# A change to a kernel

A Trainium2 kernel in Tile for eight cores. Each change is traced through the code before it is run; then its result is given, and at the end why.

## The inputs

From the reference program:

~~~python
D_MODEL = 1024
BATCH = 1
SEQ = 512
DEPTH = 2
N_MEM = 256
HEAD_DIM = 64
MIX_WIDTH = D_MODEL
MEM_HEADS = 4
MEM_WIDTH = MEM_HEADS * HEAD_DIM
MAIN_WIDTH = MIX_WIDTH - MEM_WIDTH
SB_HEADS = MAIN_WIDTH // HEAD_DIM
CONV_WIDTH = 3
D_FF = -(-8 * D_MODEL // (3 * 256)) * 256
N_A_LAYERS = DEPTH // 2
N_B_LAYERS = DEPTH - N_A_LAYERS
BLOCK_Q = 128
EPS = 1e-6
kernel_name = "shortconv_stickbreaking_yoco_hybrid"
_drawn_inputs = setup_float32
def setup_float32(seed: int = 0) -> dict:
    key = jax.random.key(0)
    ks = jax.random.split(key, 16)
    f32 = jnp.float32
    def nrm(k, shape, fan_in):
        return jax.random.normal(k, shape, f32) * (fan_in ** -0.5)
    def gain(k, shape):
        return jnp.ones(shape, f32) + 0.02 * jax.random.normal(k, shape, f32)
    x = jax.random.normal(ks[0], (BATCH, SEQ, D_MODEL), f32)
    mem = jax.random.normal(ks[1], (BATCH, N_MEM, D_MODEL), f32)
    return {
        "x": x,
        "mem": mem,
        "mix_norm": gain(ks[2], (DEPTH, D_MODEL)),
        "a_in": nrm(ks[3], (N_A_LAYERS, D_MODEL, 3 * MAIN_WIDTH + MEM_WIDTH), D_MODEL),
        "conv_w": nrm(ks[4], (N_A_LAYERS, CONV_WIDTH, MAIN_WIDTH), CONV_WIDTH),
        "b_in": nrm(ks[5], (N_B_LAYERS, D_MODEL, MAIN_WIDTH + MEM_WIDTH), D_MODEL),
        "kv_norm": gain(ks[6], (D_MODEL,)),
        "w_kv_shared": nrm(ks[7], (D_MODEL, 2 * MAIN_WIDTH), D_MODEL),
        "w_mem_kv": nrm(ks[8], (DEPTH, D_MODEL, 2 * MEM_WIDTH), D_MODEL),
        "w_o": nrm(ks[9], (DEPTH, MIX_WIDTH, D_MODEL), MIX_WIDTH),
        "ffn_norm": gain(ks[10], (DEPTH, D_MODEL)),
        "w_gate": nrm(ks[11], (DEPTH, D_MODEL, D_FF), D_MODEL),
        "w_up": nrm(ks[12], (DEPTH, D_MODEL, D_FF), D_MODEL),
        "w_down": nrm(ks[13], (DEPTH, D_FF, D_MODEL), D_FF),
        "mem_norm": gain(ks[14], (D_MODEL,)),
        "final_norm": gain(ks[15], (D_MODEL,)),
    }
def setup_float32(seed=0):
    import zlib
    import numpy as np
    out = dict(_drawn_inputs(seed))
    spreads = {}
    factors = {'kv_norm': 19.279, 'ffn_norm': 3.429, 'mem_norm': 8.0, 'final_norm': 8.218}
    for name, (base, spread) in spreads.items():
        noise = np.random.default_rng([zlib.crc32(name.encode()), seed]).standard_normal(out[name].shape)
        drawn = base * np.exp(spread * noise) if base else spread * noise
        out[name] = __import__('jax').numpy.asarray(drawn.astype(out[name].dtype))
    for name, factor in factors.items():
        out[name] = (out[name] * factor).astype(out[name].dtype)
    return out
def setup_inputs():
    return {k: jnp.asarray(v).astype(jnp.bfloat16) for k, v in setup_float32(0).items()}
~~~

## The kernel

This version passes the check below.

~~~python
import numpy as np
import ml_dtypes
import concourse.bass as bass
from concourse import mybir
F32 = mybir.dt.float32
BF = mybir.dt.bfloat16
HF = mybir.dt.float16
ACT = mybir.ActivationFunctionType
ALU = mybir.AluOpType
AX = mybir.AxisListType
CORES = ("core_a", "core_b", "hbm")
EPS = 1e-6
NSEM = 37
FW = (128, 128, 96)
def input_shard_spec():
    return {
        "x": (None, None, CORES),
        "mem": (None, None, CORES),
        "mix_norm": (None, CORES),
        "kv_norm": (CORES,),
        "ffn_norm": (None, CORES),
        "mem_norm": (CORES,),
        "final_norm": (CORES,),
        "w_o": (None, None, CORES),
        "w_gate": (None, None, CORES),
        "w_up": (None, None, CORES),
        "w_down": (None, None, CORES),
    }
def _consts():
    w = np.zeros((8, 128, 640), np.float32)
    s = np.arange(128)
    for c in range(8):
        par = c % 2
        w[c, :, 0:128] = np.eye(128)
        w[c, :, 128:256] = -(s[:, None] > s[None, :]).astype(np.float32)
        w[c, :, 256:384] = -1.0
        w[c, :, 384:512] = np.where(s[:, None] >= s[None, :], -1e9, 0.0)
        w[c, :, 512:576] = np.where(s[:, None] >= 2 * np.arange(64)[None, :] + par, -1e9, 0.0)
        w[c, :, 576] = 1.0 - par
        w[c, :, 577] = par
        w[c, :, 578:600] = 1.0
    return w.astype(ml_dtypes.bfloat16)
def kview(ap):
    return ap.rearrange("(k p) f -> p k f", p=128)
def kernel(tc, ins, outs):
    nc = tc.nc
    E = mybir.EngineType
    pid = nc.sync.partition_id()
    pidP = nc.tensor.partition_id()
    pidA = nc.scalar.partition_id()
    table = nc.inline_tensor(_consts(), name="ctable")
    with tc.sbuf_pool(name="sb", bufs=1) as sb, tc.psum_pool(name="ps", bufs=1) as pp:
        with tc.manual_schedule(engines={E.PE, E.DVE, E.Activation, E.Pool, E.SP}):
            _body(tc, ins, outs[0], sb, pp, table, pid, pidP, pidA)
def _body(tc, ins, out, sb, pp, table, pid, pidP, pidA):
    nc = tc.nc
    parP = pidP % 2
    PE, DVE, SCA, POOL, SP = nc.tensor, nc.vector, nc.scalar, nc.gpsimd, nc.sync
    mul, add, sub, mx_, mn_ = ALU.mult, ALU.add, ALU.subtract, ALU.max, ALU.min
    def S(shape, dt, name, bufs=1, tag=None):
        return sb.tile(shape, dt, name=name, tag=tag or name, bufs=bufs)
    def P(name, dt=F32, n=512):
        return pp.tile([128, n], dt, name=name, tag="mm", bufs=8)
    def H(h):
        return slice(h * 256, h * 256 + 256)
    def after(inst, dep):
        tc.add_manual_dep(inst.ins, dep.ins.name,
                          mybir.DependencyInfo(mybir.DependencyClass.Sync, mybir.DependencyReason.DATA),
                          reason="load order")
    zer = S([128, 512], BF, "zer")
    DVE.memset(zer[:], 0.0)
    def warm(n, name):
        ps = P("warm_" + name)
        for _ in range(n):
            PE.matmul(ps[:], lhsT=zer[:, 0:128], rhs=zer[:], start=True, stop=True)
    xs = S([128, 4, 128], BF, "xs")
    ms = S([128, 2, 128], BF, "ms")
    ident = S([128, 128], BF, "ident")
    cst = S([128, 448], BF, "cst")
    gr1 = S([3, 128], BF, "gr1")
    gr2 = S([6, 128], BF, "gr2")
    Gb = S([128, 128], BF, "Gb")
    DVE.memset(gr2[:], 0.0)
    onesb = S([128, 1], BF, "onesb")
    DVE.memset(onesb[:], 1.0)
    tab = table[bass.ds(pid, 1)].rearrange("a p f -> (a p) f")
    SCA.dma_start(out=ident[:], in_=table[0, :, 0:128])
    SP.dma_start(out=xs[:], in_=ins["x"][0].rearrange("(j p) d -> p j d", p=128))
    SCA.dma_start(out=gr1[0:2, :], in_=ins["mix_norm"][:, :])
    SCA.dma_start(out=gr1[2:3, :], in_=ins["mem_norm"][:].unsqueeze(0))
    SCA.dma_start(out=gr2[3:6, 0:96], in_=ins["conv_w"][0, :, bass.ds(pidA * 96, 96)])
    SCA.dma_start(out=gr2[1:3, :], in_=ins["ffn_norm"][:, :])
    SCA.dma_start(out=gr2[0:1, :], in_=ins["kv_norm"][:].unsqueeze(0))
    parb = S([128, 2], BF, "parb")
    SCA.dma_start(out=parb[:], in_=table[bass.ds(pidA, 1), :, 576:578].rearrange("a p f -> (a p) f"))
    half_pid = pid // 2
    a_in = kview(ins["a_in"][0])
    wqm0 = S([128, 8, 64], BF, "wqm0")
    wmk = S([128, 8, 2, 64], BF, "wmk")
    wmv = S([128, 8, 2, 64], BF, "wmv")
    wa = [S([128, 8, 96], BF, f"wa{i}") for i in range(3)]
    def load_wa(i):
        return SP.dma_start(out=wa[i][:], in_=a_in[:, :, bass.ds(pid * 96 + 768 * i, 96)])
    def load_wmk(l):
        return SP.dma_start(out=wmk[:, :, l, :], in_=kview(ins["w_mem_kv"][l])[:, :, bass.ds(half_pid * 64, 64)])
    def load_wmv(l):
        return SP.dma_start(out=wmv[:, :, l, :], in_=kview(ins["w_mem_kv"][l])[:, :, bass.ds(half_pid * 64 + 256, 64)])
    load_wa(1)
    SP.dma_start(out=ms[:], in_=ins["mem"][0].rearrange("(j p) d -> p j d", p=128))
    SP.dma_start(out=wqm0[:], in_=a_in[:, :, bass.ds(half_pid * 64 + 2304, 64)])
    wom = [S([64, 4, 128], BF, f"wom{l}") for l in range(2)]
    wo_main0 = S([96, 8, 128], BF, "wo_main0")
    wo1 = S([128, 8, 128], BF, "wo1")
    wg, wu, wd = [], [], []
    def alloc_ffn(l):
        wg.append(S([128, 8, 352], BF, f"wg{l}", tag="wg"))
        wu.append(S([128, 8, 352], BF, f"wu{l}", tag="wu"))
        wd.append((S([128, 8, 2, 128], BF, f"wd{l}_a", tag="wda"), S([96, 8, 128], BF, f"wd{l}_b", tag="wdb")))
    def load_gu(l, kh):
        ks = slice(kh * 4, kh * 4 + 4)
        return (SP.dma_start(out=wg[l][:, ks], in_=kview(ins["w_gate"][l])[:, ks]),
                SP.dma_start(out=wu[l][:, ks], in_=kview(ins["w_up"][l])[:, ks]))
    def load_down(l):
        wdr = ins["w_down"][l].rearrange("(r f) d -> f r d", r=8)
        return [SP.dma_start(out=wd[l][0][:], in_=wdr[0:256].rearrange("(p j) r d -> p r j d", j=2)),
                SP.dma_start(out=wd[l][1][:], in_=wdr[256:352])]
    def ffcols(j):
        return slice(j, 256, 2) if j < 2 else slice(256, 352)
    b_in = kview(ins["b_in"][0])
    wkv = kview(ins["w_kv_shared"][:, :])
    wq = S([128, 8, 192], BF, "wq")
    wk = S([128, 8, 128], BF, "wk")
    wv = S([128, 8, 128], BF, "wv")
    hf = pid * 64 + half_pid * 64
    hs = half_pid * 192 + 128
    xg0t = S([128, 2, 8, 256], HF, "xg0")
    xg0 = [xg0t[:, h] for h in range(2)]
    gg = S([128, 8, 2], F32, "gg")
    mg = S([128, 8, 256], HF, "mg")
    ss0 = S([128, 8, 6], F32, "ss0")
    ym = [S([64, 8, 128], HF, f"ym{h}") for h in range(2)]
    yc = [S([96, 8, 256], HF, f"yc{h}") for h in range(2)]
    xf = [S([128, 8, 256], HF, f"xf{h}") for h in range(2)]
    ssf = [[S([128, 8, 2], F32, f"ssf{l}_{h}") for h in range(2)] for l in range(2)]
    hid = [[S([FW[j], 8, 256], HF, f"hid_{j}{h}") for h in range(2)] for j in range(3)]
    x2gt = S([128, 2, 8, 256], HF, "x2gt")
    x2g = [x2gt[:, h] for h in range(2)]
    ss2 = [S([128, 8, 2], F32, f"ss2{h}") for h in range(2)]
    yat = [S([128, 8, 256], HF, f"yat{h}") for h in range(2)]
    og = [xg0[0], S([128, 8, 128], HF, "og1"), S([128, 8, 128], HF, "og2")]
    sso = [S([128, 8, 2], F32, "sso0"), S([128, 8, 1], F32, "sso1"), S([128, 8, 1], F32, "sso2")]
    shared = [*xg0, gg, mg, ss0, *ym, *yc, *xf, *ssf[0], *ssf[1], *hid[0], *hid[1], *hid[2], *x2g, *ss2, *yat, *sso, *og[1:]]
    def full(t):
        return t if isinstance(t, bass.AP) else t[:]
    hx = S([128, 8], F32, "nhalf")
    POOL.memset(hx[:], -0.5)
    q1 = S([128, 512], HF, "q1")
    with tc.collective(replica_groups=[list(range(8))], shared_outs=[full(t) for t in shared], sems=NSEM) as cc:
        used = [0]
        open_ = {}
        def gather(dst, src, group=None, last=False):
            if group in open_:
                sem, n0, dsts = open_[group]
            else:
                sem, n0, dsts = cc.sems[used[0]], 0, []
                used[0] += 1
            dst = full(dst)
            n0 += cc.remote_dma_broadcast_einops(dst, src, remote_sem=sem, repeat="R p f -> S p R f")
            dsts = dsts + [dst]
            if group is None or last:
                cc.wait_inc(sem, n0, acquire=dsts)
                open_.pop(group, None)
            else:
                open_[group] = (sem, n0, dsts)
        def sumsq(dst, src, tag):
            sq = S([128, 512], BF, "sq_" + tag, bufs=2, tag="sq")
            SCA.activation(sq[:, 0:256], src, ACT.Square)
            def rest():
                ps = P("ssp_" + tag)
                for j in range(2):
                    PE.matmul(ps[:, j:j + 1], lhsT=sq[:, j * 128:(j + 1) * 128], rhs=one, start=True, stop=True)
                sl_ = S([128, 2], F32, "ssl" + tag)
                p = DVE.tensor_copy(sl_[:], ps[:, 0:2])
                gather(dst, sl_[:])
                return p
            return rest
        def mean_sq(gss, n, tag):
            t = S([128, 8], F32, "rs_" + tag, bufs=2, tag="rs")
            DVE.reduce_sum(t[:, 0:n], gss.rearrange("p r n -> p n r"), axis=AX.X)
            t2 = S([128, 8], F32, "rs2_" + tag, bufs=2, tag="rs2")
            DVE.tensor_scalar(t2[:, 0:n], t[:, 0:n], 1.0 / 1024.0, EPS, op0=mul, op1=add)
            return t2
        def rstd(dst, gss, n, tag, dst32=None):
            t2 = mean_sq(gss, n, tag)
            POOL.tensor_tensor(dst, t2[:, 0:n], hx[:, 0:n], op=ALU.pow)
            if dst32 is not None:
                POOL.tensor_tensor(dst32, t2[:, 0:n], hx[:, 0:n], op=ALU.pow)
        def bcast_ps(r, n, tag):
            ps = P("bc_" + tag)
            for j in range(n):
                PE.matmul(ps[:, j * 128:(j + 1) * 128], lhsT=r[:, j:j + 1].to_broadcast([128, 128]),
                          rhs=identh[:], start=True, stop=True)
            return ps
        def bcast(dst, r, n, tag, dve=False):
            ps = bcast_ps(r, n, tag)
            if dve:
                DVE.tensor_copy(dst, ps[:, 0:n * 128])
            else:
                SCA.activation(dst, ps[:, 0:n * 128], ACT.Copy)
        SCA.preload_act_table_set("exp_and_others")
        warm(7, "a")
        gc1p = P("gc1p", BF, 1024)
        PE.transpose(gc1p[:, 0:3], gr1[:], ident[0:3, 0:3])
        xps = [P(f"xps{h}", BF, 1024) for h in range(2)]
        for j in range(4):
            PE.transpose(xps[j // 2][:, (j % 2) * 128:(j % 2 + 1) * 128], xs[:, j, :], ident[:])
        gc1 = S([128, 3], F32, "gc1")
        DVE.tensor_copy(gc1[:], gc1p[:, 0:3])
        xT_g = S([128, 512], HF, "xT_g")
        negT, neg1, maskF, maskS = cst[:, 0:128], cst[:, 128:256], cst[:, 256:384], cst[:, 384:448]
        one = onesb[:]
        p = DVE.tensor_scalar(xT_g[:, H(0)], xps[0][:, 0:256], gc1[:, 0:1], None, op0=mul)
        gather(xg0[0], xT_g[:, H(0)])
        after(load_wa(2), p)
        load_wa(0)
        load_wmk(0)
        warm(2, "a2")
        sq0 = S([128, 512], BF, "sq_x", bufs=2, tag="sq")
        for h in range(2):
            SCA.activation(sq0[:, H(h)], xps[h][:, 0:256], ACT.Square)
        mps = P("mps", BF, 1024)
        for j in range(2):
            PE.transpose(mps[:, j * 128:(j + 1) * 128], ms[:, j, :], ident[:])
        mT_g = S([128, 256], HF, "mT_g")
        DVE.tensor_scalar(mT_g[:], mps[:, 0:256], gc1[:, 2:3], None, op0=mul)
        sqm = S([128, 512], BF, "sq_m", bufs=2, tag="sq")
        SCA.activation(sqm[:, 0:256], mps[:, 0:256], ACT.Square)
        warm(5, "a3")
        ssp = P("ssp0")
        for j in range(6):
            src = sq0[:, j * 128:(j + 1) * 128] if j < 4 else sqm[:, (j - 4) * 128:(j - 3) * 128]
            PE.matmul(ssp[:, j:j + 1], lhsT=src, rhs=one, start=True, stop=True)
        ssl0 = S([128, 6], F32, "ssl0")
        p = DVE.tensor_copy(ssl0[:], ssp[:, 0:6])
        gather(ss0, ssl0[:])
        gather(mg, mT_g[:])
        p = DVE.tensor_scalar(xT_g[:, H(1)], xps[1][:, 0:256], gc1[:, 0:1], None, op0=mul)
        gather(xg0[1], xT_g[:, H(1)])
        after(load_wmv(0), p)
        SP.dma_start(out=cst[:, 0:448], in_=tab[:, 128:576])
        SP.dma_start(out=wo_main0[:], in_=ins["w_o"][0, 0:768, :].rearrange("(r p) d -> p r d", p=96))
        SP.dma_start(out=wom[0][:], in_=ins["w_o"][0, 768:1024, :].rearrange("(h p) d -> p h d", p=64))
        load_wmk(1)
        alloc_ffn(0)
        xT = S([128, 512], F32, "xT", bufs=2, tag="xres")
        for h in range(2):
            DVE.tensor_copy(xT[:, H(h)], xps[h][:, 0:256])
        identh = S([128, 128], HF, "identh")
        DVE.tensor_copy(identh[:], ident[:])
        par = S([128, 2], F32, "par")
        DVE.tensor_copy(par[:], parb[:])
        par8 = S([128, 2], F32, "par8")
        DVE.tensor_scalar(par8[:], par[:], 0.125, None, op0=mul)
        gc2 = S([128, 6], F32, "gc2")
        g_ffn = [gc2[:, 1:2], gc2[:, 2:3]]
        dg = S([96, 3, 96], HF, "dg")
        xTgf = S([128, 512], F32, "xTgf", tag="xgf")
        cu = S([96, 514], HF, "cu")
        DVE.memset(cu[:, 0:2], 0.0)
        def second_gains():
            ps = P("gc2p", BF, 1024)
            PE.transpose(ps[:, 0:6], gr2[:], ident[0:6, 0:6])
            DVE.tensor_copy(gc2[:], ps[:, 0:6])
            ggl = S([128, 2], F32, "ggl")
            DVE.tensor_copy(ggl[:, 0:1], gc1[:, 1:2])
            DVE.tensor_copy(ggl[:, 1:2], gc2[:, 0:1])
            gather(gg, ggl[:])
        class MemAttn:
            def __init__(s, l):
                s.l, s.st = l, [{}, {}]
            def q(s, i, w, xt):
                ps = s.st[i]["qps"] = P(f"qm{s.l}{i}")
                for k in range(8):
                    PE.matmul(ps[0:64, 0:128], lhsT=w(k), rhs=xt[:, i, k, bass.ds(parP * 128, 128)], start=k == 0, stop=k == 7)
            def select(s, i, r, dve=False):
                n = f"{s.l}{i}"
                q = s.st[i]["q"] = S([64, 128], HF, "qsel" + n, tag=f"qsel{i}")
                if dve:
                    DVE.tensor_copy(q[:], s.st[i]["qps"][0:64, 0:128])
                else:
                    SCA.activation(q[:], s.st[i]["qps"][0:64, 0:128], ACT.Copy)
                t = S([128, 1], F32, "sct" + n)
                sc = s.st[i]["sc"] = S([128, 1], F32, "sc" + n)
                DVE.tensor_scalar(t[:], r[:, 2 * i:2 * i + 1], par8[:, 0:1], None, op0=mul)
                DVE.scalar_tensor_tensor(sc[:], r[:, 2 * i + 1:2 * i + 2], par8[:, 1:2], t[:], op0=mul, op1=add)
            def scores(s, i, kT):
                n = f"{s.l}{i}"
                sp = s.st[i]["s"] = P("msc" + n)
                PE.matmul(sp[:, 0:256], lhsT=s.st[i]["q"][:], rhs=kT[:], start=True, stop=True)
                mx = S([128, 1], F32, "mx" + n)
                DVE.reduce_max(mx[:], sp[:, 0:256], axis=AX.X)
                nb = s.st[i]["nb"] = S([128, 1], F32, "nb" + n)
                DVE.scalar_tensor_tensor(nb[:], mx[:], -1.0, s.st[i]["sc"][:], op0=mul, op1=mul)
            def exps(s, i):
                n = f"{s.l}{i}"
                pe = s.st[i]["pe"] = S([128, 256], F32, "pe" + n, tag=f"pe{i}")
                sm = s.st[i]["sm"] = S([128, 1], F32, "sm" + n)
                SCA.activation(pe[:], s.st[i]["s"][:, 0:256], ACT.Exp, bias=s.st[i]["nb"][:], scale=s.st[i]["sc"][:], accum_out=sm[:])
            def norm(s, i):
                n = f"{s.l}{i}"
                rc = S([128, 1], F32, "rc" + n)
                DVE.reciprocal(rc[:], s.st[i]["sm"][:])
                pn = s.st[i]["pn"] = S([128, 256], HF, "pn" + n, tag=f"pn{i}")
                DVE.tensor_scalar(pn[:], s.st[i]["pe"][:], rc[:], None, op0=mul)
            def transp(s, i, act=False):
                n = f"{s.l}{i}"
                pt = P("pt" + n, HF, 1024)
                for kt in range(2):
                    PE.transpose(pt[:, kt * 128:(kt + 1) * 128], s.st[i]["pn"][:, kt * 128:(kt + 1) * 128], identh[:])
                pT = s.st[i]["pT"] = S([128, 256], HF, "pT" + n, tag=f"pT{i}")
                if act:
                    SCA.activation(pT[:], pt[:, 0:256], ACT.Copy)
                else:
                    DVE.tensor_copy(pT[:], pt[:, 0:256])
            def out(s, i, v, act=False):
                n = f"{s.l}{i}"
                yo = P("yo" + n)
                for kt in range(2):
                    PE.matmul(yo[0:64, 0:128], lhsT=v[:, kt, s.l * 64:(s.l + 1) * 64], rhs=s.st[i]["pT"][:, kt * 128:(kt + 1) * 128],
                              start=kt == 0, stop=kt == 1)
                ys = S([64, 128], HF, "yms" + n, tag=f"yms{i}")
                p = SCA.activation(ys[:], yo[0:64, 0:128], ACT.Copy) if act else DVE.tensor_copy(ys[:], yo[0:64, 0:128])
                gather(ym[i], ys[:])
                return p
        def proj(w, M, rhs, ps, h):
            for k in range(8):
                PE.matmul(ps[0:M, 0:256], lhsT=w(k), rhs=rhs[h][:, k, :], start=k == 0, stop=k == 7)
        def mem_k(l):
            ps = P(f"mk{l}")
            for k in range(8):
                PE.matmul(ps[0:64, 0:256], lhsT=wmk[:, k, l, :], rhs=mg[:, k, :], start=k == 0, stop=k == 7)
            t = S([64, 256], HF, f"kTm{l}")
            DVE.tensor_tensor(t[:], ps[0:64, 0:256], rBm[0:64, :], op=mul)
            return t
        vm = S([128, 2, 128], HF, "vm")
        def mem_v(l):
            ps = P(f"mv{l}")
            for i in range(2):
                for k in range(8):
                    PE.matmul(ps[:, i * 64:(i + 1) * 64], lhsT=mg[:, k, i * 128:(i + 1) * 128], rhs=wmv[:, k, l, :],
                              start=k == 0, stop=k == 7)
            for i in range(2):
                SCA.activation(vm[:, i, l * 64:(l + 1) * 64], ps[:, i * 64:(i + 1) * 64], ACT.Copy, scale=r0[:, 4 + i:5 + i])
        r0 = S([128, 6], F32, "r0")
        r0h = S([128, 6], HF, "r0h")
        rr = S([128, 4], F32, "rr")
        rrh = S([128, 4], BF, "rrh")
        rrl = S([128, 4], BF, "rrl")
        def norms0():
            t2 = mean_sq(ss0[:], 6, "0")
            for c in (0, 4, 2):
                POOL.tensor_tensor(r0h[:, c:c + 2], t2[:, c:c + 2], hx[:, 0:2], op=ALU.pow)
            DVE.reciprocal(rr[:], t2[:, 0:4])
            DVE.tensor_copy(rrh[:], rr[:])
            DVE.tensor_tensor(rrl[:], rr[:], rrh[:], op=sub)
        rBm = S([128, 256], F32, "rBm")
        y0 = S([96, 512], HF, "y0")
        m0 = MemAttn(0)
        class Conv:
            def __init__(s, h):
                s.h = h
            def c(s):
                s.cps = P(f"cps{s.h}")
                proj(lambda k: wa[1][:, k, :], 96, xg0, s.cps, s.h)
                s.c_ = S([96, 256], F32, f"c{s.h}", bufs=2, tag="c_")
                SCA.activation(s.c_[:], s.cps[0:96, 0:256], ACT.Copy)
            def u(s):
                ps = P(f"ups{s.h}")
                proj(lambda k: wa[2][:, k, :], 96, xg0, ps, s.h)
                s.cur = S([96, 256], F32, f"cur{s.h}", bufs=2, tag="cur")
                DVE.tensor_tensor(s.cur[:], ps[0:96, 0:256], s.c_[:], op=mul)
            def b(s):
                ps = P(f"bps{s.h}")
                proj(lambda k: wa[0][:, k, :], 96, xg0, ps, s.h)
                s.b_ = S([96, 256], F32, f"b{s.h}", bufs=2, tag="b_")
                SCA.activation(s.b_[:], ps[0:96, 0:256], ACT.Copy)
            def norms(s):
                s.bc = [P(f"bc0{s.h}"), None]
                for j in range(2):
                    c = 2 * s.h + j
                    for t, r in enumerate((rrh, rrl)):
                        PE.matmul(s.bc[0][:, j * 128:(j + 1) * 128], lhsT=r[:, c:c + 1].to_broadcast([128, 128]),
                                  rhs=ident[:], start=t == 0, stop=t == 1)
                s.bc[1] = bcast_ps(r0h[:, 2 * s.h:2 * s.h + 2], 2, f"1{s.h}")
                DVE.tensor_tensor(cu[:, 2 + s.h * 256:258 + s.h * 256], s.bc[0][0:96, 0:256], s.cur[:], op=mul)
                s.br = S([96, 256], F32, f"br{s.h}", bufs=2, tag="br")
                DVE.tensor_tensor(s.br[:], s.bc[1][0:96, 0:256], s.b_[:], op=mul)
            def conv(s):
                ps = P(f"conv{s.h}")
                for i in range(3):
                    PE.matmul(ps[0:96, 0:256], lhsT=dg[:, i, :], rhs=cu[:, s.h * 256 + i:s.h * 256 + i + 256],
                              start=i == 0, stop=i == 2)
                p = DVE.tensor_tensor(y0[:, H(s.h)], ps[0:96, 0:256], s.br[:], op=mul)
                gather(yc[s.h], y0[:, H(s.h)])
                return p
        c0, c1 = Conv(0), Conv(1)
        qw0 = lambda k: wqm0[:, k, :]
        warm(2, "b")
        c0.c()
        m0.q(0, qw0, xg0t)
        second_gains()
        for i in range(3):
            DVE.tensor_scalar(dg[:, i, :], ident[0:96, 0:96], gc2[0:96, 3 + i:4 + i], None, op0=mul)
        norms0()
        c0.u()
        c0.b()
        c0.norms()
        bcast(rBm[:], r0h[:, 4:6], 2, "m")
        DVE.tensor_copy(r0[:], r0h[:])
        kT0 = mem_k(0)
        m0.select(0, r0)
        p = c0.conv()
        after(load_gu(0, 0)[0], p)
        load_wmv(1)
        m0.scores(0, kT0)
        m0.exps(0)
        c1.c()
        m0.norm(0)
        mem_v(0)
        c1.u()
        m0.transp(0)
        m0.q(1, qw0, xg0t)
        p = m0.out(0, vm)
        after(load_gu(0, 1)[0], p)
        m0.select(1, r0)
        c1.b()
        m0.scores(1, kT0)
        m0.exps(1)
        DVE.tensor_scalar(xTgf[:], xT[:], g_ffn[0], None, op0=mul)
        def send_x(dst, dst_ss, acc, res_g, res, gcol, h, l, x_new, then=None):
            pay = S([128, 256], HF, f"pay{l}{h}", bufs=2, tag="pay")
            p = DVE.scalar_tensor_tensor(pay[:], acc, gcol, res_g[:, H(h)], op0=mul, op1=add)
            gather(dst[h], pay[:])
            if then:
                then()
            DVE.tensor_tensor(x_new[:, H(h)], acc, res[:, H(h)], op=add)
            return p, sumsq(dst_ss[h], x_new[:, H(h)], f"f{l}{h}")
        x1 = S([128, 512], F32, "x1", bufs=2, tag="xres")
        def wo0(h):
            acc = P(f"wo0{h}")
            for r in range(8):
                PE.matmul(acc[:, 0:256], lhsT=wo_main0[:, r, :], rhs=yc[h][:, r, :], start=r == 0, stop=False)
            for m in range(4):
                PE.matmul(acc[:, 0:256], lhsT=wom[0][:, m, :], rhs=ym[h][:, 2 * m:2 * m + 2, :], start=False, stop=m == 3)
            return send_x(xf, ssf[0], acc[:, 0:256], xTgf, xT, g_ffn[0], h, 0, x1)
        p, sum00 = wo0(0)
        c1.norms()
        c1.conv()
        m0.norm(1)
        kTm1 = mem_k(1)
        m0.transp(1)
        sum00()
        mem_v(1)
        p = m0.out(1, vm)
        a = SP.dma_start(out=wk[:, :, 0:64], in_=wkv[:, :, bass.ds(hs, 64)])
        after(a, p)
        SP.dma_start(out=wk[:, :, 64:128], in_=wkv[:, :, bass.ds(hf, 64)])
        load_down(0)
        SP.dma_start(out=Gb[:], in_=ins["final_norm"][:].unsqueeze(0).to_broadcast([128, 128]))
        SCA.preload_act_table_set("silu_and_others")
        def ffn(l, mid, hooks, between, finish, pieces):
            rB = S([128, 512], F32, f"rBf{l}", bufs=2, tag="rB")
            hl = [S([FW[j], 512], HF, f"hl{l}_{j}", tag=f"hl{j}") for j in range(3)]
            def evac(gu, j, h):
                M = FW[j]
                gs = S([128, 256], HF, f"gs{l}{j}{h}", bufs=2, tag="gs")
                DVE.tensor_tensor(gs[0:M], gu[0:M, 0:256], rB[0:M, H(h)], op=mul)
                sg = S([128, 256], HF, f"sg{l}{j}{h}", bufs=2, tag="sg")
                SCA.activation(sg[0:M], gs[0:M], ACT.Silu)
                us = S([128, 256], HF, f"us{l}{j}{h}", bufs=2, tag="us")
                DVE.tensor_tensor(us[0:M], gu[0:M, 256:512], rB[0:M, H(h)], op=mul)
                p = DVE.tensor_tensor(hl[j][:, H(h)], us[0:M], sg[0:M], op=mul)
                if h == 0 or (l == 1 and j < 2):
                    gather(hid[j][h], hl[j][:, H(h)], f"hid{l}{h}", j == 2 - h)
                else:
                    gather(hid[j][h], hl[j][:, H(h)])
                if j == 2 and h == 0:
                    rstd(rrs[1][:], ssf[l][1][:], 2, f"f{l}1")
                hooks(j, h, p)
            last_sum = None
            rrs = [S([128, 2], HF, f"rf{l}{h}") for h in range(2)]
            wait = None
            for n in range(6):
                h, j = n // 3, n % 3
                M = FW[j]
                gu = P(f"gu{l}{j}{h}")
                for w, o in ((wg[l], 0), (wu[l], 256)):
                    for k in range(8):
                        PE.matmul(gu[0:M, o:o + 256], lhsT=w[:, k, ffcols(j)], rhs=xf[h][:, k, :],
                                  start=k == 0, stop=k == 7)
                    if n == 1 and o == 0 and l == 1:
                        last_sum = mid()
                    if j == 1 and o == 0:
                        bcast(rB[:, H(h)], rrs[h], 2, f"f{l}{h}")
                        if h or l:
                            evac(*wait)
                if n == 0:
                    rstd(rrs[0][:], ssf[l][0][:], 2, f"f{l}0")
                    if l == 0:
                        last_sum = mid()
                if n == 1:
                    last_sum()
                    if l == 0:
                        evac(*wait)
                if j:
                    evac(gu, j, h)
                wait = (gu, j, h)
            for n, (h, c0_, c1_) in enumerate(pieces):
                if l == 1:
                    dps = []
                    for t0 in range(c0_, c1_, 128):
                        dp = P(f"dn1{n}{t0}")
                        t = h * 256 + t0
                        PE.matmul(dp[:, 0:128], lhsT=x3h[:, t:t + 128], rhs=identh[:], start=True, stop=False)
                        for j in range(3):
                            for r in range(8):
                                PE.matmul(dp[:, 0:128], lhsT=hid[j][h][:, r, t0:t0 + 128],
                                          rhs=wd[l][0][:, r, j, :] if j < 2 else wd[l][1][:, r, :],
                                          start=False, stop=(j == 2 and r == 7))
                        dps.append(dp)
                    finish(n, dps)
                    continue
                dp = P(f"dn{l}{n}")
                for j in range(3):
                    for r in range(8):
                        PE.matmul(dp[:, 0:c1_ - c0_], lhsT=wd[l][0][:, r, j, :] if j < 2 else wd[l][1][:, r, :],
                                  rhs=hid[j][h][:, r, c0_:c1_], start=(j == 0 and r == 0), stop=(j == 2 and r == 7))
                        if n == 1 and j == 1 and r == 3:
                            between()
                finish(n, dp)
        wqh = S([128, 8, 192], HF, "wqh")
        wkh = S([128, 8, 128], HF, "wkh")
        wvh = S([128, 8, 128], HF, "wvh")
        gq8 = S([128, 8], F32, "gq8")
        DVE.tensor_scalar(gq8[:], gg[:, :, 0], 0.125, None, op0=mul)
        def scale_w(dst, src, c, g):
            for k in range(8):
                if k < 4:
                    DVE.tensor_scalar(dst[:, k, c], src[:, k, c], g(k), None, op0=mul)
                else:
                    SCA.activation(dst[:, k, c], src[:, k, c], ACT.Copy, scale=g(k))
        gkv = lambda k: gg[:, k, 1:2]
        gm = lambda k: gg[:, k, 0:1]
        def hooks0(j, h, p):
            if (j, h) == (0, 0):
                a = SP.dma_start(out=wv[:, :, 0:64], in_=wkv[:, :, bass.ds(hf + 768, 64)])
                after(a, p)
                SP.dma_start(out=wv[:, :, 64:128], in_=wkv[:, :, bass.ds(hs + 768, 64)])
            elif (j, h) == (2, 0):
                a = SP.dma_start(out=wq[:, :, 128:192], in_=b_in[:, :, bass.ds(half_pid * 64 + 768, 64)])
                after(a, p)
                scale_w(wqh, wq, slice(0, 128), lambda k: gq8[:, k:k + 1])
            elif (j, h) == (1, 0):
                scale_w(wkh, wk, slice(0, 128), gkv)
            elif (j, h) == (1, 1):
                scale_w(wvh, wv, slice(0, 128), gkv)
            elif (j, h) == (2, 1):
                scale_w(wqh, wq, slice(128, 192), gm)
        r2 = S([128, 4], F32, "r2")
        r2h = S([128, 4], HF, "r2h")
        x2 = S([128, 512], F32, "x2", bufs=2, tag="xres")
        sums2 = []
        x2gf = S([128, 512], F32, "x2gf", tag="xgf2")
        def finish0(h, dp):
            if h == 1:
                rstd(r2h[:, 0:2], ss2[0][:], 2, "20", r2[:, 0:2])
            pay = S([128, 256], HF, f"pay2{h}", bufs=2, tag="pay")
            DVE.tensor_tensor(pay[:], dp[:, 0:256], x1[:, H(h)], op=add)
            gather(x2g[h], pay[:])
            DVE.tensor_tensor(x2[:, H(h)], dp[:, 0:256], x1[:, H(h)], op=add)
            if h == 0:
                x2gf_(0)
            sums2.append(sumsq(ss2[h], x2[:, H(h)], f"2{h}"))
            if h == 0:
                SCA.preload_act_table_set("softplus")
        def x2gf_(h):
            DVE.tensor_scalar(x2gf[:, H(h)], x2[:, H(h)], g_ffn[1], None, op0=mul)
        def between0():
            sums2[0]()
        def mid0():
            p, f = wo0(1)
            a = SP.dma_start(out=wq[:, :, 0:64], in_=b_in[:, :, bass.ds(hs, 64)])
            after(a, p)
            SP.dma_start(out=wq[:, :, 64:128], in_=b_in[:, :, bass.ds(hf, 64)])
            return f
        ffn(0, mid0, hooks0, between0, finish0, ((0, 0, 256), (1, 0, 256)))
        rB2 = S([128, 512], F32, "rB2", bufs=2, tag="rB")
        v1 = S([128, 4, 128], HF, "v1")
        kT1 = S([128, 512], HF, "kT1")
        m1 = MemAttn(1)
        qw1 = lambda k: wqh[:, k, 128:192]
        kq = [None, None]
        def k_proj(h):
            kq[h] = (P(f"kps{h}"), P(f"qps1{h}"))
            proj(lambda k: wkh[:, k, :], 128, x2g, kq[h][0], h)
        def q_proj(h, ks=range(8)):
            for k in ks:
                PE.matmul(kq[h][1][:, 0:256], lhsT=wqh[:, k, 0:128], rhs=x2g[h][:, k, :], start=k == 0, stop=k == 7)
        def k_evac(h):
            DVE.tensor_tensor(kT1[:, H(h)], kq[h][0][:, 0:256], rB2[:, H(h)], op=mul)
        def q_evac(h):
            DVE.tensor_tensor(q1[:, H(h)], kq[h][1][:, 0:256], rB2[:, H(h)], op=mul)
        def v_proj(h):
            ps = P(f"vps{h}")
            for i in range(2):
                for k in range(8):
                    PE.matmul(ps[:, i * 128:(i + 1) * 128], lhsT=x2g[h][:, k, i * 128:(i + 1) * 128], rhs=wvh[:, k, :],
                              start=k == 0, stop=k == 7)
            return ps
        def v_evac(h, ps):
            for i in range(2):
                DVE.tensor_scalar(v1[:, 2 * h + i, :], ps[:, i * 128:(i + 1) * 128], r2[:, 2 * h + i:2 * h + i + 1], None, op0=mul)
        class Chunk:
            def __init__(s, name, *parts):
                s.name, s.parts, o = name, [], 0
                for qb, w in parts:
                    s.parts.append((qb, w, o))
                    o += (qb + 1) * w
                s.n = o
            def z(s):
                s.zp = z = P("z" + s.name)
                for qb, w, o in s.parts:
                    if w == 128:
                        rows, mask = slice(64, 128), maskF
                        q = q1[rows, qb * 128:(qb + 1) * 128]
                    else:
                        rows, mask = slice(0, 64), maskS
                        q = q1[rows].rearrange("p (i two) -> p two i", two=2)[:, bass.ds(parP, 1), qb * 64:(qb + 1) * 64]
                        q = q.rearrange("p a f -> p (a f)")
                    for kt in range(qb + 1):
                        last = kt == qb
                        c = slice(o + kt * w, o + (kt + 1) * w)
                        PE.matmul(z[:, c], lhsT=kT1[rows, kt * 128:(kt + 1) * 128], rhs=q, start=True, stop=not last)
                        if last:
                            PE.matmul(z[:, c], lhsT=ident[:], rhs=mask, start=False, stop=True)
            def soft(s):
                n = s.n
                s.L = S([128, 512], F32, "L" + s.name, bufs=3, tag="L")
                SCA.activation(s.L[:, 0:n], s.zp[:, 0:n], ACT.Softplus)
            def spls(s):
                n = s.n
                s.sp = S([128, 512], BF, "sp" + s.name, bufs=4, tag="sp")
                POOL.tensor_copy(s.sp[:, 0:n], s.L[:, 0:n])
                s.ls = S([128, 512], BF, "ls" + s.name, bufs=4, tag="ls")
                DVE.tensor_tensor(s.ls[:, 0:n], s.zp[:, 0:n], s.L[:, 0:n], op=sub)
            def tail(s):
                n = s.n
                s.tl = tl = P("tl" + s.name)
                PE.matmul(tl[:, 0:n], lhsT=ident[:], rhs=s.ls[:, 0:n], start=True, stop=False)
                for qb, w, o in s.parts:
                    for d in range(1, qb + 1):
                        m = (qb + 1 - d) * w
                        PE.matmul(tl[:, o:o + m], lhsT=neg1, rhs=s.sp[:, o + d * w:o + d * w + m], start=False, stop=False)
                PE.matmul(tl[:, 0:n], lhsT=negT, rhs=s.sp[:, 0:n], start=False, stop=True)
            def a(s):
                s.av = S([128, 512], HF, "a" + s.name, bufs=5, tag="av")
                SCA.activation(s.av[:, 0:s.n], s.tl[:, 0:s.n], ACT.Exp)
            def out(s, yps, i):
                qb, w, o = s.parts[i]
                if w == 128:
                    dst, v = yps[0][0:64, (qb % 2) * 128:(qb % 2) * 128 + 128], v1[:, :, 0:64]
                else:
                    dst, v = yps[1][:, (qb % 2) * 64:(qb % 2) * 64 + 64], v1[:]
                for kt in range(qb + 1):
                    PE.matmul(dst, lhsT=v[:, kt, :], rhs=s.av[:, o + kt * w:o + (kt + 1) * w], start=kt == 0, stop=kt == qb)
        cA, cB, cC = Chunk("A", (3, 128)), Chunk("B", (3, 64), (2, 64)), Chunk("C", (2, 128))
        cD, cE = Chunk("D", (1, 128), (0, 128)), Chunk("E", (1, 64), (0, 64))
        def yout(h, yps):
            yl = S([128, 256], HF, f"yl{h}")
            SCA.activation(yl[0:64, :], yps[0][0:64, 0:256], ACT.Copy)
            p = DVE.tensor_tensor(yl[64:128, :].rearrange("p (i two) -> p two i", two=2),
                              yps[1][64:128, 0:128].unsqueeze(1).to_broadcast([64, 2, 128]),
                              par[64:128].unsqueeze(2).to_broadcast([64, 2, 128]), op=mul)
            gather(yat[h], yl[:])
            return p
        x3 = S([128, 512], F32, "x3", bufs=2, tag="xres")
        def wo1_(h, then=None):
            acc = P(f"wo1{h}")
            for r in range(8):
                PE.matmul(acc[:, 0:256], lhsT=wo1[:, r, :], rhs=yat[h][:, r, :], start=r == 0, stop=False)
            for m in range(4):
                PE.matmul(acc[:, 0:256], lhsT=wom[1][:, m, :], rhs=ym[h][:, 2 * m:2 * m + 2, :], start=False, stop=m == 3)
            _, f = send_x(xf, ssf[1], acc[:, 0:256], x2gf, x2, g_ffn[1], h, 1, x3, then)
            return f
        k_proj(0)
        q_proj(0, range(4))
        late = sums2[1]()
        alloc_ffn(1)
        wo1v = ins["w_o"][1, 0:768, :].rearrange("(p t d) c -> d p t c", t=3, d=64)
        wo1d = wo1[:].rearrange("d (p t) c -> d p t c", t=2)
        a = SP.dma_start(out=wo1d[0:64, :, 0, :], in_=wo1v[:, :, 0, :])
        after(a, late)
        SP.dma_start(out=wo1d[0:64, :, 1, :], in_=wo1v[:, :, 1, :])
        for t in range(2):
            SP.dma_start(out=wo1d[64:128, :, t, :], in_=wo1v[:, :, 2, :])
        SP.dma_start(out=wom[1][:], in_=ins["w_o"][1, 768:1024, :].rearrange("(h p) d -> p h d", p=64))
        load_gu(1, 0)
        load_gu(1, 1)
        bcast(rB2[:, H(0)], r2h[:, 0:2], 2, "20")
        q_proj(0, range(4, 8))
        m1.q(0, qw1, x2gt)
        k_evac(0)
        q_evac(0)
        rstd(r2h[:, 2:4], ss2[1][:], 2, "21", r2[:, 2:4])
        cD.z()
        cE.z()
        cD.soft()
        cE.soft()
        SCA.preload_act_table_set("exp_and_others")
        k_proj(1)
        cD.spls()
        cE.spls()
        m1.select(0, r2, dve=True)
        cD.tail()
        cE.tail()
        m1.scores(0, kTm1)
        cD.a()
        cE.a()
        bcast(rB2[:, H(1)], r2h[:, 2:4], 2, "21", dve=True)
        m1.exps(0)
        SCA.preload_act_table_set("softplus")
        q_proj(1)
        k_evac(1)
        m1.norm(0)
        q_evac(1)
        vp = v_proj(0)
        m1.transp(0)
        v_evac(0, vp)
        cA.z()
        cA.soft()
        m1.out(0, vm)
        yA = P("yAf"), P("yAs")
        for i in range(2):
            cD.out(yA, i)
        for i in range(2):
            cE.out(yA, i)
        p = yout(0, yA)
        after(load_down(1)[0], p)
        cB.z()
        cC.z()
        cB.soft()
        cC.soft()
        SCA.preload_act_table_set("exp_and_others")
        cA.spls()
        cB.spls()
        cC.spls()
        vp = v_proj(1)
        m1.q(1, qw1, x2gt)
        m1.select(1, r2, dve=True)
        v_evac(1, vp)
        x2gf_(1)
        def m1_scores():
            m1.scores(1, kTm1)
            m1.exps(1)
        sum10 = wo1_(0, m1_scores)
        cA.tail()
        cB.tail()
        cA.a()
        cB.a()
        m1.norm(1)
        sum10()
        cC.tail()
        m1.transp(1)
        cC.a()
        m1.out(1, vm)
        yB = P("yBf"), P("yBs")
        cB.out(yB, 0)
        cB.out(yB, 1)
        cA.out(yB, 0)
        cC.out(yB, 0)
        yout(1, yB)
        SCA.preload_act_table_set("silu_and_others")
        epsb = S([128, 1], F32, "epsb")
        POOL.memset(epsb[:], EPS)
        ros = {}
        def final_r(n, w):
            t = S([128, 2], F32, f"rso{n}")
            DVE.reduce_sum(t[:, 0:w], sso[n][:, :, 0:w].rearrange("p r n -> p n r"), axis=AX.X)
            sd = S([128, 2], F32, f"sdo{n}")
            SCA.activation(sd[:, 0:w], t[:, 0:w], ACT.Sqrt, bias=epsb[:], scale=1.0 / 1024.0)
            ros[n] = S([128, 2], F32, f"ro{n}")
            DVE.reciprocal(ros[n][:, 0:w], sd[:, 0:w])
        def final_out(n, j):
            ob = S([128, 8, 128], BF, f"ob{n}{j}", bufs=4, tag="ob")
            DVE.tensor_scalar(ob[:], og[n][:, :, j * 128:(j + 1) * 128], ros[n][:, j:j + 1], None, op0=mul)
            t0 = (n + j + (n > 0)) * 128
            SP.dma_start(out=out[0, t0:t0 + 128, :].rearrange("p (r d) -> p r d", r=8), in_=ob[:])
        PIECES = ((0, 0, 256), (1, 0, 128), (1, 128, 256))
        x3h = S([128, 512], HF, "x3h")
        def finish1(n, dps):
            if n == 0:
                SCA.preload_act_table_set("sqrt_and_others")
            w = len(dps)
            sl_ = S([128, 2], F32, f"sslo{n}")
            junk = S([128, 512], BF, f"sqo{n}", bufs=2, tag="sq")
            pay = S([128, 2, 128], HF, f"payo{n}", bufs=2, tag="pay")
            for j in range(w):
                SCA.activation(junk[:, j * 128:(j + 1) * 128], dps[j][:, 0:128], ACT.Square, accum_out=sl_[:, j:j + 1])
                DVE.tensor_tensor(pay[:, j, :], dps[j][:, 0:128], Gb[:], op=mul)
            gather(sso[n], sl_[:, 0:w], "o0" if n == 0 else None)
            gather(og[n], pay[:, 0:w].rearrange("p j f -> p (j f)"), "o0" if n == 0 else None, True)
            if n == 1:
                final_r(0, 2)
                final_out(0, 0)
            if n == 2:
                final_out(0, 1)
                final_r(1, 1)
                final_out(1, 0)
                final_r(2, 1)
                final_out(2, 0)
        def hooks1(j, h, p):
            if (j, h) == (2, 0):
                DVE.tensor_copy(x3h[:], x3[:])
        ffn(1, lambda: wo1_(1), hooks1, lambda: None, finish1, PIECES)
~~~

## The check

Each version is built for the chip and then run in the instruction-level simulator with its race detector on. The run must end, and the outputs must be finite and agree with the reference within bounds. A version can fail by a data race, a semaphore race, a deadlock, NaN or inf, wrong values, a read of memory that it has not written, or a refusal by the build. The simulator fills memory that was never written with NaN and refuses most reads of bytes that still belong to an earlier tile. Tile gives a tile its slot at its first write; tiles of one tag take their slots in the order in which the code first writes them, while other ready work may be reordered; a deadlock over slots is found when the kernel is built.

## Change 1, to the kernel above

~~~diff
--- before.py
+++ after.py
@@ -10,7 +10,7 @@
 AX = mybir.AxisListType
 CORES = ("core_a", "core_b", "hbm")
 EPS = 1e-6
-NSEM = 37
+NSEM = 34
 FW = (128, 128, 96)
 def input_shard_spec():
     return {
@@ -330,7 +330,7 @@
                               start=kt == 0, stop=kt == 1)
                 ys = S([64, 128], HF, "yms" + n, tag=f"yms{i}")
                 p = SCA.activation(ys[:], yo[0:64, 0:128], ACT.Copy) if act else DVE.tensor_copy(ys[:], yo[0:64, 0:128])
-                gather(ym[i], ys[:])
+                gather(ym[i], ys[:], "y10" if n == "10" else "yc1" if n == "01" else None, n == "01") if n != "11" else gather(ym[i], ys[:], "y11")
                 return p
         def proj(w, M, rhs, ps, h):
             for k in range(8):
@@ -369,9 +369,12 @@
         class Conv:
             def __init__(s, h):
                 s.h = h
-            def c(s):
+            def c(s, mid=None):
                 s.cps = P(f"cps{s.h}")
-                proj(lambda k: wa[1][:, k, :], 96, xg0, s.cps, s.h)
+                for k in range(8):
+                    if k == 4 and mid:
+                        mid()
+                    PE.matmul(s.cps[0:96, 0:256], lhsT=wa[1][:, k, :], rhs=xg0[s.h][:, k, :], start=k == 0, stop=k == 7)
                 s.c_ = S([96, 256], F32, f"c{s.h}", bufs=2, tag="c_")
                 SCA.activation(s.c_[:], s.cps[0:96, 0:256], ACT.Copy)
             def u(s):
@@ -401,7 +404,7 @@
                     PE.matmul(ps[0:96, 0:256], lhsT=dg[:, i, :], rhs=cu[:, s.h * 256 + i:s.h * 256 + i + 256],
                               start=i == 0, stop=i == 2)
                 p = DVE.tensor_tensor(y0[:, H(s.h)], ps[0:96, 0:256], s.br[:], op=mul)
-                gather(yc[s.h], y0[:, H(s.h)])
+                gather(yc[s.h], y0[:, H(s.h)], "yc1" if s.h else None)
                 return p
         c0, c1 = Conv(0), Conv(1)
         qw0 = lambda k: wqm0[:, k, :]
@@ -422,14 +425,15 @@
         p = c0.conv()
         after(load_gu(0, 0)[0], p)
         load_wmv(1)
-        m0.scores(0, kT0)
-        m0.exps(0)
-        c1.c()
+        def m0_scores():
+            m0.scores(0, kT0)
+            m0.exps(0)
+        c1.c(m0_scores)
+        mem_v(0)
         m0.norm(0)
-        mem_v(0)
+        m0.q(1, qw0, xg0t)
+        m0.transp(0)
         c1.u()
-        m0.transp(0)
-        m0.q(1, qw0, xg0t)
         p = m0.out(0, vm)
         after(load_gu(0, 1)[0], p)
         m0.select(1, r0)
@@ -437,14 +441,14 @@
         m0.scores(1, kT0)
         m0.exps(1)
         DVE.tensor_scalar(xTgf[:], xT[:], g_ffn[0], None, op0=mul)
-        def send_x(dst, dst_ss, acc, res_g, res, gcol, h, l, x_new, then=None):
+        def send_x(dst, dst_ss, acc, res_g, res, gcol, h, l, x_new):
             pay = S([128, 256], HF, f"pay{l}{h}", bufs=2, tag="pay")
             p = DVE.scalar_tensor_tensor(pay[:], acc, gcol, res_g[:, H(h)], op0=mul, op1=add)
             gather(dst[h], pay[:])
-            if then:
-                then()
-            DVE.tensor_tensor(x_new[:, H(h)], acc, res[:, H(h)], op=add)
-            return p, sumsq(dst_ss[h], x_new[:, H(h)], f"f{l}{h}")
+            def residual():
+                DVE.tensor_tensor(x_new[:, H(h)], acc, res[:, H(h)], op=add)
+                return sumsq(dst_ss[h], x_new[:, H(h)], f"f{l}{h}")
+            return p, residual
         x1 = S([128, 512], F32, "x1", bufs=2, tag="xres")
         def wo0(h):
             acc = P(f"wo0{h}")
@@ -453,11 +457,12 @@
             for m in range(4):
                 PE.matmul(acc[:, 0:256], lhsT=wom[0][:, m, :], rhs=ym[h][:, 2 * m:2 * m + 2, :], start=False, stop=m == 3)
             return send_x(xf, ssf[0], acc[:, 0:256], xTgf, xT, g_ffn[0], h, 0, x1)
-        p, sum00 = wo0(0)
+        p, res00 = wo0(0)
         c1.norms()
+        sum00 = res00()
+        kTm1 = mem_k(1)
         c1.conv()
         m0.norm(1)
-        kTm1 = mem_k(1)
         m0.transp(1)
         sum00()
         mem_v(1)
@@ -500,6 +505,8 @@
                                   start=k == 0, stop=k == 7)
                     if n == 1 and o == 0 and l == 1:
                         last_sum = mid()
+                    if (l, n, o) in ((0, 1, 256), (1, 2, 0)):
+                        last_sum()
                     if j == 1 and o == 0:
                         bcast(rB[:, H(h)], rrs[h], 2, f"f{l}{h}")
                         if h or l:
@@ -508,10 +515,8 @@
                     rstd(rrs[0][:], ssf[l][0][:], 2, f"f{l}0")
                     if l == 0:
                         last_sum = mid()
-                if n == 1:
-                    last_sum()
-                    if l == 0:
-                        evac(*wait)
+                if n == 1 and l == 0:
+                    evac(*wait)
                 if j:
                     evac(gu, j, h)
                 wait = (gu, j, h)
@@ -559,9 +564,9 @@
             elif (j, h) == (2, 0):
                 a = SP.dma_start(out=wq[:, :, 128:192], in_=b_in[:, :, bass.ds(half_pid * 64 + 768, 64)])
                 after(a, p)
+                scale_w(wkh, wk, slice(0, 128), gkv)
+            elif (j, h) == (0, 1):
                 scale_w(wqh, wq, slice(0, 128), lambda k: gq8[:, k:k + 1])
-            elif (j, h) == (1, 0):
-                scale_w(wkh, wk, slice(0, 128), gkv)
             elif (j, h) == (1, 1):
                 scale_w(wvh, wv, slice(0, 128), gkv)
             elif (j, h) == (2, 1):
@@ -589,6 +594,7 @@
             sums2[0]()
         def mid0():
             p, f = wo0(1)
+            f = f()
             a = SP.dma_start(out=wq[:, :, 0:64], in_=b_in[:, :, bass.ds(hs, 64)])
             after(a, p)
             SP.dma_start(out=wq[:, :, 64:128], in_=b_in[:, :, bass.ds(hf, 64)])
@@ -681,16 +687,16 @@
             p = DVE.tensor_tensor(yl[64:128, :].rearrange("p (i two) -> p two i", two=2),
                               yps[1][64:128, 0:128].unsqueeze(1).to_broadcast([64, 2, 128]),
                               par[64:128].unsqueeze(2).to_broadcast([64, 2, 128]), op=mul)
-            gather(yat[h], yl[:])
+            gather(yat[h], yl[:], f"y1{h}", True)
             return p
         x3 = S([128, 512], F32, "x3", bufs=2, tag="xres")
-        def wo1_(h, then=None):
+        def wo1_(h):
             acc = P(f"wo1{h}")
             for r in range(8):
                 PE.matmul(acc[:, 0:256], lhsT=wo1[:, r, :], rhs=yat[h][:, r, :], start=r == 0, stop=False)
             for m in range(4):
                 PE.matmul(acc[:, 0:256], lhsT=wom[1][:, m, :], rhs=ym[h][:, 2 * m:2 * m + 2, :], start=False, stop=m == 3)
-            _, f = send_x(xf, ssf[1], acc[:, 0:256], x2gf, x2, g_ffn[1], h, 1, x3, then)
+            _, f = send_x(xf, ssf[1], acc[:, 0:256], x2gf, x2, g_ffn[1], h, 1, x3)
             return f
         k_proj(0)
         q_proj(0, range(4))
@@ -759,23 +765,23 @@
         m1.select(1, r2, dve=True)
         v_evac(1, vp)
         x2gf_(1)
-        def m1_scores():
-            m1.scores(1, kTm1)
-            m1.exps(1)
-        sum10 = wo1_(0, m1_scores)
+        res10 = wo1_(0)
+        m1.scores(1, kTm1)
+        m1.exps(1)
+        sum10 = res10()
         cA.tail()
         cB.tail()
         cA.a()
         cB.a()
         m1.norm(1)
+        cC.tail()
+        cC.a()
+        m1.transp(1)
         sum10()
-        cC.tail()
-        m1.transp(1)
-        cC.a()
-        m1.out(1, vm)
         yB = P("yBf"), P("yBs")
         cB.out(yB, 0)
         cB.out(yB, 1)
+        m1.out(1, vm)
         cA.out(yB, 0)
         cC.out(yB, 0)
         yout(1, yB)
@@ -821,4 +827,4 @@
         def hooks1(j, h, p):
             if (j, h) == (2, 0):
                 DVE.tensor_copy(x3h[:], x3[:])
-        ffn(1, lambda: wo1_(1), hooks1, lambda: None, finish1, PIECES)
+        ffn(1, lambda: wo1_(1)(), hooks1, lambda: None, finish1, PIECES)
~~~

### Trace

1. Hunks, in diff order.
 - `NSEM` goes from 37 to 34.
 - `MemAttn.out`: `ym[i]` goes into group "y10", "yc1" (last), "y11" or None, by `n`.
 - `Conv.c(mid)`: the eight matmuls are inlined, with a callback at k == 4.
 - `Conv.conv`: `yc[1]` opens group "yc1".
 - Layer 0 order: scores run inside `c1.c`; `mem_v(0)` precedes norm; `m0.q(1)` and `m0.transp(0)` precede `c1.u`.
 - `send_x`: the residual and `sumsq` become a returned closure; `then` is gone.
 - `res00`, `sum00`, `mem_k(1)` move ahead of `c1.conv`.
 - `ffn`: `last_sum` moves to (0,1,256) and (1,2,0).
 - `hooks0`: `wkh` scaling moves to (2,0) and `wqh` to (0,1).
 - `mid0` calls `f()`; `yout` closes group "y1h"; `wo1_` loses `then`; layer 1 order changes; the layer 1 `mid` calls the closure.

2. Semaphore count. Does 34 suffice for `cc.sems[used[0]]`? Counting the old version: `xg0[0]`, `ss0`, `mg`, `xg0[1]`, `gg` make 5. `yc0`, `ym0`, `xf0`, `yc1`, `ssf00`, `ym1` make 11. In ffn 0, `xf1`, `ssf01`, one group for `hid00` and three singles for h = 1 make 17. `x2g` twice and `ss2` twice make 21. `ym0`, `yat0`, `xf0`, `ssf10`, `ym1`, `yat1` make 27. In ffn 1, `xf1`, `ssf11`, group hid10, group hid11 and a single j = 2 make 32. The end takes 1 + 2 + 2, making 37. The new groups each merge two into one, three times: 34. The last index is 33, in range.

3. Group protocol. For n = "00" the first branch gives group None, so `ym[0]` waits at once; None is never a key in `open_`. For n = "01" the call is group "yc1" with last True. It must come after `c1.conv()`: the code has `c1.conv()`, `m0.norm(1)`, `m0.transp(1)`, `sum00()`, `mem_v(1)`, `m0.out(1, vm)`. The key is open by then, `n0` is the sum of both broadcasts, and `acquire=dsts` names `yc[1]` and `ym[1]`. "y10" opens at `m1.out(0, vm)` and closes at `yout(0, yA)` with `f"y1{h}"`, True. "y11" opens at `m1.out(1, vm)`, now after the two `cB.out` calls and still before `yout(1, yB)`. Every group closes exactly once.

4. Is a destination read before its acquire? `yc[1]` and `ym[1]` are read by `wo0(1)` in `mid0`, at n == 0 of ffn 0, after the close. `ym[0]` in layer 1 is read by `wo1_(0)`, after `yout(0)`. `ym[1]` is read by `wo1_(1)` in ffn 1, after `yout(1)`. Can one wait be met by a subset of increments? It waits only for the total `n0` on a semaphore nobody else uses, so a subset falls short. The Trainium skill's DMA page, "DMA: Bandwidth & Descriptors", warns that an intermediate count does not say which bytes landed; here no intermediate count is waited on. That closes the sharing.

5. Can a peer overwrite `ym[0]` of this core while `wo0(0)` still reads it? The layer 1 `m1.out(0)` runs on data from `x2g`, which acquires from all eight cores. Each core's `x2g` send depends on its layer 0 FFN, downstream of xf from all cores, and each `xf[0]` payload is computed from the finished `wo0(0)` accumulator. For `ym[1]` the chain runs through `xf[1]`. Both chains survive the regrouping.

6. `c1.c(m0_scores)`. k = 0..3 go into `cps1` with start at k = 0; then `m0.scores(0, kT0)` writes `msc00`, another tile of tag "mm" and so another bank; then k = 4..7 continue. Does the start flag of scores clear the open sum? The skill's PSUM page confines the clear to the bank written, and two live tiles do not share one. `q` was selected before and `kT0` built before. Operands `wa[1][:, k, :]` and `xg0[1][:, k, :]` are the ones `proj` formed. No fault.

7. Layer 0 reorder. `mem_v(0)` reads `mg`, `wmv` and `r0`, whose copy `DVE.tensor_copy(r0[:], r0h[:])` stands earlier. `m0.transp(0)` still follows `m0.norm(0)`. `m0.out(0, vm)` follows both `mem_v(0)` and `transp(0)`. `select(1)` follows `q(1)`. `c1.u` needs `c1.c_`, written at the end of `c1.c`. `mem_k(1)` needs `wmk[:, :, 1, :]` (loaded by `load_wmk(1)`) and `rBm`; both precede.

8. PSUM slots, eight in tag "mm". In c1: `cps1` and `msc00` are 2 live. Then `mv0`, `qm01`, `pt00`, `ups1`, `yo00`: `qm01` stays until `select(1)`, the rest drain in turn, so at most 4. At `wo0(0)` the accumulator stays through `c1.norms`, which adds `bc01` and `bc11`: 3 live, freed by `res00`. In layer 1, `wo10` and `msc11` give 2; after `res10` come `tlA` and `tlB`, then `tlC`, `pt11`, `ssp`, then `yB` (2) and `yo11`. Walking each queue in program order, no first write needs a ninth slot, so no slot cycle appears.

9. SBUF tags. "xres" has two slots: `xT`, `x1`, `x2`, `x3`. `x1` is first written in `res00`. `x2`, first written in `finish0(0)`, needs `xT` released; its last reader is the residual of `wo0(1)`, run by `f = f()` inside `mid0`, earlier. `x3` is first written in `res10()` and needs `x1` freed; its last reader is `finish0(1)`. Tag "sq": each `sumsq` tile is read by its own `rest` before the second next one is written. "pay": each is sent before the second next is needed.

10. Closures. `wo0(0)` returns `(p, residual)`; `res00()` returns `rest`; `sum00()` runs it. In `mid0`, `f = f()` gives `rest`. For layer 1, `wo1_` returns residual and `lambda: wo1_(1)()` gives `rest`. `last_sum` at (0,1,256): set at n == 0. At (1,2,0): set at n == 1, o == 0. Each fires once. `rstd(rrs[1], ssf[l][1])` sits in the evac of j = 2, h = 0, after the n = 2 loops, so the gather of `ssf[1][1]` precedes it. `x3h` is copied in `hooks1` at (2,0), after both halves of `x3`.

11. `hooks0`. Hook (0,1) fires at n = 4 through `if h or l: evac(*wait)`; `wq[:, :, 0:128]` was requested in `mid0`. Hook (2,0) requests `wq[:, :, 128:192]` and scales `wkh` from `wk`, loaded before ffn 0; columns 128:192 are scaled at (2,1). `k_proj(0)` and `q_proj(0)` come after ffn 0. The SP request order is unchanged.

12. Layer 1 tail. `m1.transp(1)` follows `m1.norm(1)`; `cC.a` comes after `cC.tail` and before `cC.out`. `m1.scores(1)` uses `sc` from `select(1)`, earlier. `sum10()` sends `ssf[1][0]` before ffn 1 reads it. The internals of `wait_inc` are not printed; the counts passed to it are consistent.

13. Weighing. No step found a fault: semaphores fit exactly, groups close before their readers, closures run once, slots suffice. The riskiest new access is the layer 1 read of `ym[0]` without its own wait; `gather(yat[h], yl[:], f"y1{h}", True)` acquires it before `wo1_(0)`. A pass is forecast, with remaining doubt in the unseen collective code.

Verdict before the run: it passes the check (chance of passing: 88 in 100).

### Result

The version passed the check.

## Why change 1 passed

A near version read memory that it had not written, or went out of bounds:

~~~text
concourse.bass_interp.WorkerFailure: Worker process crashed during simulation: 1 (exit code 1), 2 (exit code 1), 3 (exit code 1), 4 (exit code 1), 5 (exit code 1), 6 (exit code 1), 7 (exit code 1), 8 (exit code 1)
Worker 1 raised RuntimeError: Attempt to read data for sbuf tensor ssf0_1_156 (id: 40) accessed memory that's uninitialized
(The other workers' errors are in this exception's `raised`, and on stderr.)
~~~

From that version to this one:

~~~diff
--- before.py
+++ after.py
@@ -506,4 +506,6 @@
                     if n == 1 and o == 0 and l == 1:
                         last_sum = mid()
+                    if (l, n, o) in ((0, 1, 256), (1, 2, 0)):
+                        last_sum()
                     if j == 1 and o == 0:
                         bcast(rB[:, H(h)], rrs[h], 2, f"f{l}{h}")
@@ -514,6 +516,4 @@
                     if l == 0:
                         last_sum = mid()
-                    if n == 2 - (l == 0) and o == 256 - 256 * l:
-                        last_sum()
                 if n == 1 and l == 0:
                     evac(*wait)
~~~

The change moves the call that runs `rest` for the second half, and it could most easily break there. `rest` does `gather(dst, sl_[:])`, which fills `ssf[l][1]`; `rstd(rrs[1][:], ssf[l][1][:], 2, f"f{l}1")` reads that tile in `evac` for j = 2, h = 0, at n = 2.

This version puts the call inside the loop over w and o: `if (l, n, o) in ((0, 1, 256), (1, 2, 0)): last_sum()`. For l = 0, `mid()` sets `last_sum` at n = 0 and it is called at n = 1. For l = 1 it is set at n = 1, o = 0 and called at n = 2, o = 0. Both calls precede the `evac` that reads the sums.

The near version put `if n == 2 - (l == 0) and o == 256 - 256 * l` under `if n == 0:`. There n is 0 while the test asks for 1 or 2, so `last_sum()` never ran. So no core sent its `ssf[0][1]`, and the message reports the read that followed: `ssf0_1_156` "accessed memory that's uninitialized". For l = 1 the same omission would leave `ssf[1][1]` unwritten (not run).

The deciding rule, from the code and the message, is that a buffer's only filling call must be reached before its first read. As a settled fact, `wait_inc` cannot supply data never sent.

On a chip. No chip run of this version is shown, and a pass in the simulator leaves that open.

The trace in hindsight. Step 10 decided it: it places `last_sum` at (0,1,256) and (1,2,0) and puts the `rstd` read after the n = 2 loops, which is where the near version broke. Step 13 ranked `ym[0]` as riskiest, though the near version failed on `ssf[0][1]`. One line of step 1 is false, without bearing on the verdict: only `mem_k(1)` moves ahead of `c1.conv`. The residual, which ran inside `wo0(0)`, moves back behind `c1.norms`, and the call `sum00()` stays after `m0.transp(1)`.

The recount gives 37 before and 34 now, as step 2 has it. Step 8 closes the slot question from a partial walk of the queues; the pass settles that the build found no cycle. Step 12 left the inside of `wait_inc` open; the settled facts say that later accesses of the `acquire=` buffers wait for the count, which supports steps 3 and 4.

To carry over. When a deferred send is moved within a loop, evaluate its condition by hand with the enclosing block's loop values, and check that it is reached before the first read of what it fills.
